# A change to a kernel

A Trainium2 kernel in Tile. Each change is traced through the code before it is run; then its result is given, and at the end why.

## The inputs

From the reference program:

~~~python
D_MODEL = 1024
BATCH = 1
SEQ = 512
DEPTH = 2
N_META = 16
CHUNK = 64
PAD = CHUNK - N_META
D_FF = 2816
EPS = 1e-6
N_MIXERS = 2
N_RET = (DEPTH + 1) // 2
N_GLA = DEPTH // 2
RET_HEADS = 4
RET_DK = D_MODEL // RET_HEADS
RET_DV = 2 * D_MODEL // RET_HEADS
RET_IN = 2 * D_MODEL + 4 * D_MODEL
ROPE_BASE = 10000.0
GLA_HEADS = 4
GLA_DK = D_MODEL // 2 // GLA_HEADS
GLA_DV = D_MODEL // GLA_HEADS
GLA_RANK = 16
GLA_TAU = 16.0
GLA_HK = GLA_HEADS * GLA_DK
GLA_HV = GLA_HEADS * GLA_DV
GLA_IN = 2 * GLA_HK + 2 * GLA_HV + GLA_RANK
kernel_name = "hybrid_retnet_gla_macaron_meta"
_drawn_inputs = setup_inputs
def setup_inputs(seed: int = 0) -> dict:
    key = jax.random.key(seed)
    ks = jax.random.split(key, 20)
    nrm = lambda k, shape, fan_in: jax.random.normal(k, shape, jnp.float32) * (fan_in ** -0.5)
    gain = lambda k, shape: 1.0 + 0.01 * jax.random.normal(k, shape, jnp.float32)
    return {
        "x": jax.random.normal(ks[0], (BATCH, SEQ, D_MODEL), jnp.float32),
        "meta_tokens": jax.random.normal(ks[1], (N_META, D_MODEL), jnp.float32),
        "norm_ffn1": gain(ks[2], (DEPTH, D_MODEL)),
        "ffn1_w_in": nrm(ks[3], (DEPTH, D_MODEL, 2 * D_FF), D_MODEL),
        "ffn1_w_out": nrm(ks[4], (DEPTH, D_FF, D_MODEL), D_FF),
        "norm_mix": gain(ks[5], (DEPTH, D_MODEL)),
        "norm_ffn2": gain(ks[6], (DEPTH, D_MODEL)),
        "ffn2_w_in": nrm(ks[7], (DEPTH, D_MODEL, 2 * D_FF), D_MODEL),
        "ffn2_w_out": nrm(ks[8], (DEPTH, D_FF, D_MODEL), D_FF),
        "ret_w_in": nrm(ks[9], (N_RET, D_MODEL, RET_IN), D_MODEL),
        "ret_head_norm": gain(ks[10], (N_RET, RET_HEADS, RET_DV)),
        "ret_w_out": nrm(ks[11], (N_RET, RET_HEADS * RET_DV, D_MODEL), RET_HEADS * RET_DV),
        "gla_w_in": nrm(ks[12], (N_GLA, D_MODEL, GLA_IN), D_MODEL),
        "gla_w_gate": nrm(ks[13], (N_GLA, GLA_RANK, GLA_HK), GLA_RANK),
        "gla_b_gate": 0.1 * jax.random.normal(ks[14], (N_GLA, GLA_HK), jnp.float32),
        "gla_head_norm": gain(ks[15], (N_GLA, GLA_HEADS, GLA_DV)),
        "gla_w_out": nrm(ks[16], (N_GLA, GLA_HV, D_MODEL), GLA_HV),
        "final_norm": gain(ks[17], (D_MODEL,)),
    }
def setup_inputs(seed=0):
    import zlib
    import numpy as np
    out = dict(_drawn_inputs(seed))
    spreads = {}
    factors = {'norm_ffn1': 6.463,
     'norm_mix': 3.266,
     'norm_ffn2': 26.076,
     'ret_head_norm': 31.301,
     'gla_b_gate': 3.061,
     'gla_head_norm': 64.0,
     'final_norm': 32.907}
    for name, (base, spread) in spreads.items():
        noise = np.random.default_rng([zlib.crc32(name.encode()), seed]).standard_normal(out[name].shape)
        drawn = base * np.exp(spread * noise) if base else spread * noise
        out[name] = __import__('jax').numpy.asarray(drawn.astype(out[name].dtype))
    for name, factor in factors.items():
        out[name] = (out[name] * factor).astype(out[name].dtype)
    return out
~~~

## The kernel

This version passes the check below. Parts that the changes do not touch are left out, as marked.

~~~python
import collections
from contextlib import ExitStack
import numpy as np
import concourse.bass as bass
import concourse.tile as tile
from concourse import mybir
from concourse._compat import with_exitstack
F32 = mybir.dt.float32
F32R = mybir.dt.float32r
I32 = mybir.dt.int32
AF = mybir.ActivationFunctionType
ALU = mybir.AluOpType
P = 128
D = 1024
KD = D // P
NM = 16
T = 528
EPS = 1e-6
NF = 22
GROUPS = ((0, 4), (4, 6), (6, 10), (10, 14), (14, 18), (18, 22))
HALVES = ((0, 264), (264, 528))
# ... lines 22 to 31 stand in the diff
AHEAD = 5
G_F1, G_MIX, G_F2, G_FIN, G_RH, G_GH, G_BG = 0, 16, 32, 48, 56, 72, 80
NG = 84
class Weights:
    UNIT = ("a11", "s2", "s1", "s3", "a12", "s4", "a22")
    FIRST = ("s2", "s1", "a11", "s3", "a12", "s4", "a22")
    def __init__(self, tc, ctx, raw_bufs=4, bufs=7):
        self.nc = tc.nc
        self.raw_pool = ctx.enter_context(tc.tile_pool(name="wraw", bufs=raw_bufs))
        self.pool = ctx.enter_context(tc.tile_pool(name="wsplit", bufs=bufs))
        self.raw_bufs, self.bufs = raw_bufs, bufs
        self.chunks, self.raw = [], {}
        self.plan, self.parts, self.sums = [], {}, {}
        self.loaded = self.done = self.split = self.taken = 0
        self.live = set()
        self.sum_pool = None
    def add(self, key, ap):
        n = ap.shape[1]
        c = len(self.chunks)
# ... lines 51 to 57 stand in the diff
            if q == "s3":
                between()
            self.plan.append((key + (q,), c, q, PW, {"s4": c, "a22": c + 1}.get(q)))
    def _load(self):
        while self.loaded < min(self.done + self.raw_bufs, len(self.chunks)):
            ap = self.chunks[self.loaded]
            t = self.raw_pool.tile([P, CW], F32, tag="raw", name=f"raw{self.loaded}")
# ... lines 65 to 68 left out
        V = self.nc.vector
# ... lines 70 to 75 left out
            a, b, op = {"s1": ("a21", "a22", V.tensor_add), "s2": ("s1", "a11", V.tensor_sub),
                        "s3": ("a11", "a21", V.tensor_sub), "s4": ("a12", "s2", V.tensor_sub)}[q]
# ... lines 78 to 90 left out
            hi = self.pool.tile([P, PW], F32R, tag="hi", name=f"whi{i}")
# ... lines 92 to 101 left out
        bufs = self.raw_bufs
# ... lines 103 to 105 left out
    def get(self, key):
        i = self.taken
        assert self.plan[i][0] == key, (self.plan[i][0], key)
        n = 1
        while len(key) == len(self.plan[i][0]) and i + n < len(self.plan) and self.plan[i + n][0] == key:
            n += 1
        self.taken += n
        self.live.update(range(i, i + n))
        self._split(i + n)
        return [(j,) + self.parts.pop(j) for j in range(i, i + n)]
    @staticmethod
    def at(w, c):
        _, hi, lo = w[c // PW]
        c %= PW
        return hi[:, c:c + P], lo[:, c:c + P]
    def fetch(self, ahead=AHEAD):
        self._split(self.taken + ahead)
    def free(self, w):
        self.live.difference_update(j for j, _, _ in w)
@with_exitstack
def trunk(ctx, tc, a):
    nc = tc.nc
    V, S, G = nc.vector, nc.scalar, nc.gpsimd
    const = ctx.enter_context(tc.tile_pool(name="const", bufs=1))
    resid = ctx.enter_context(tc.tile_pool(name="resid", bufs=1))
    upool = ctx.enter_context(tc.tile_pool(name="upool", bufs=1))
    tmp = ctx.enter_context(tc.tile_pool(name="tmp", bufs=2))
    acc = ctx.enter_context(tc.tile_pool(name="acc", bufs=2, space=bass.MemoryType.PSUM))
    W = Weights(tc, ctx)
    def plan_ffn(w_in, w_out, layer, which):
        def out(gi, ds):
            f0, f1 = GROUPS[gi]
            for d in ds:
                W.add((which, layer, "o", gi, d), w_out[layer, d, :, f0 * P:f1 * P])
        for gi, (f0, f1) in enumerate(GROUPS):
# ... lines 141 to 147 left out
            for f in range(f0, f1, 2):
                for s, o in (("g", 0), ("u", NF)):
                    mine, ds = ds[:per], ds[per:]
# ... lines 151 to 153 left out
                    out(gi - 1, mine[per // 2:])
        out(len(GROUPS) - 1, range(KD))
    def plan_ro(h):
        for dp in range(4):
            W.add(("ro", h, dp), a["ret_o"][h, dp])
    def plan_ret():
# ... lines 160 to 173 stand in the diff
        for p in range(2):
            for h in (2 * p, 2 * p + 1):
                W.add(("gq", h), a["gla_in"][h])
                if h == 0:
                    W.add(("gw",), a["gla_gate"])
                W.add(("gk", h), a["gla_in"][4 + h])
# ... lines 180 to 200 left out
    gains = const.tile([P, NG], F32, name="gains")
# ... lines 202 to 211 left out
    ones = const.tile([P, P], F32, name="ones")
# ... lines 213 to 215 left out
    uh = [upool.tile([P, T], F32R, tag=f"uh{d}", name=f"uh{d}") for d in range(KD)]
    ul = [upool.tile([P, T], F32R, tag=f"ul{d}", name=f"ul{d}") for d in range(KD)]
    rb = upool.tile([P, T], F32, tag="rb", name="rb")
    rc = upool.tile([P, 8], F32, tag="rc", name="rc")
    count = [0]
    pend = collections.deque()
    def later(n, fn):
        pend.append([n, fn])
    def hook():
        W.fetch()
        if pend:
            pend[0][0] -= 1
            if pend[0][0] <= 0:
                pend.popleft()[1]()
    def drain_pending():
        while pend:
            pend.popleft()[1]()
    def mm3(ps, lh, ll, rh, rl, start, stop, **kw):
        nc.tensor.matmul(ps, lhsT=lh, rhs=rh, start=start, stop=False, **kw)
        nc.tensor.matmul(ps, lhsT=lh, rhs=rl, start=False, stop=False, **kw)
        nc.tensor.matmul(ps, lhsT=ll, rhs=rh, start=False, stop=stop, **kw)
    other = {}
    def psum_pool(banks):
        count[0] += 1
        other["banks"], other["turn"] = banks, 0
        return tc.tile_pool(name=f"psum{count[0]}", bufs=1, space=bass.MemoryType.PSUM)
    def acc_tile(name):
        other["turn"] += 1
        if other["banks"] == 2 and other["turn"] % 3 == 0:
            return other["pool"].tile([P, 2, 512], F32, tag="acc", name=name)
        return acc.tile([P, 2, 512], F32, tag="acc", name=name)
    def bank(name):
        return other["pool"].tile([P, 512], F32, tag="bank", name=name, bufs=other["banks"])
    def proj(ps_out, w, off, nk, xh, xl, rng):
        for k in range(nk):
            mm3(ps_out, *W.at(w, off + k * P),
                xh[k][:, rng[0]:rng[1]], xl[k][:, rng[0]:rng[1]], k == 0, k == nk - 1)
# ... lines 253 to 278 stand in the diff
        t0 = min(b[0] for b in by)
        sq = tmp.tile([P, T], F32, tag="sqa", name=f"sqa_{name}", bufs=1)
        def scaled(d):
            g = gains[:, gcol + d:gcol + d + 1]
            split_scaled(uh[d][:, t0:], ul[d][:, t0:], x[d][:, t0:], g)
# ... lines 284 to 287 left out
                t = tmp.tile([P, T], F32, tag="sg", name=f"sq_{name}_{d}")
# ... lines 289 to 299 left out
        def stats():
            st = bank(f"st_{name}")
            col, first = 0, True
            cols = []
            for b0, w, nb, _ in by:
                for j in range(nb):
                    nc.tensor.matmul(st[:w, col + j:col + j + 1], lhsT=sq[:, b0 + j * w:b0 + (j + 1) * w],
                                     rhs=ones[:, 0:1], start=first, stop=b0 == by[-1][0] and j == nb - 1,
                                     skip_group_check=True)
# ... lines 309 to 317 stand in the diff
                n = m // nb
                V.tensor_tensor(dg[:w, b0:b0 + m].rearrange("p (j t) -> p j t", j=nb),
                                ident[:w, :n].unsqueeze(1).broadcast_to([w, nb, n]),
                                r.unsqueeze(2).broadcast_to([w, nb, n]), ALU.mult)
            def spread():
                for b0, w, nb, m in by:
                    bc = bank(f"bc_{name}_{b0}")
                    nc.tensor.matmul(bc[:, :m], lhsT=ones[:w, :], rhs=dg[:w, b0:b0 + m], start=True, stop=True)
                    S.copy(rb[:, b0:b0 + m], bc[:, :m])
            later(2, spread)
        feed.scaled, feed.squared, feed.gcol = scaled, squared, gcol
        return feed
    def split_scaled(hi, lo, src, by_row):
        S.activation(hi, src, AF.Copy, scale=by_row)
        V.scalar_tensor_tensor(lo, src, by_row, hi.bitcast(F32), ALU.mult, ALU.subtract)
    def pair(t, halves):
# ... lines 334 to 339 stand in the diff
        wd = a1 - a0
        with tc.tile_pool(name=f"h_{me}", bufs=10) as hp, tc.tile_pool(name=f"t_{me}", bufs=1) as tp, \
                tc.tile_pool(name=f"s_{me}", bufs=4) as sp, psum_pool(4) as pp:
            W.sum_pool = sp
            other["pool"] = pp
            th = [tp.tile([P, 4, 264], F32R, tag=f"th{k}", name=f"th{me}{k}") for k in range(4)]
            tl = [tp.tile([P, 4, 264], F32R, tag=f"tl{k}", name=f"tl{me}{k}") for k in range(4)]
            def hidden(f, hh, hl, up):
                hh.append(hp.tile([P, T], F32R, tag="hh", name=f"hh{me}{f}"))
                hl.append(hp.tile([P, T], F32R, tag="hl", name=f"hl{me}{f}"))
                split(hh[-1][:, a0:], hl[-1][:, a0:], up[:, a0:])
            def tiles(s, f):
                return tmp.tile([P, T], F32, tag={"g": "sg", "u": "hf"}[s], name=f"{s}{me}{f}")
            normed = [None] * KD
            def norm(k):
                normed[k] = hp.tile([P, T], F32, tag=("hh", "hl")[k // 4], name=f"un{me}{k}")
                V.scalar_tensor_tensor(normed[k][:, a0:], x[k][:, a0:], gains[:, gcol + k:gcol + k + 1], rb[:, a0:],
# ... lines 357 to 408 stand in the diff
                    V.tensor_mul(view(sg), o, view(rb))
                S.activation(sg[:, a0:], sg[:, a0:], AF.Silu)
                for o, view in outs["u"]:
                    V.tensor_mul(view(up), o, view(rb))
                V.tensor_mul(up[:, a0:], up[:, a0:], sg[:, a0:])
                hidden(f, hh, hl, up)
# ... lines 415 to 417 left out
            for gi, (f0, f1) in enumerate(GROUPS):
                hh, hl = [], []
                for f in range(f0, f1 if gi == 0 else f0):
                    ps, outs = {}, {}
                    for s in "gu":
# ... lines 423 to 436 left out
                        if (s, f) == (("g", 1) if late else ("u", 0)):
                            drain_pending()
# ... lines 439 to 449 left out
                for f in range(f0, f0 if gi == 0 else f1, 2):
                    sg, up = [], []
                    for s in "gu":
                        res = [tiles(s, f + i) for i in range(2)]
                        mine, todo = todo[:per], todo[per:]
                        def done(i, hf, a_, b_):
                            o = res[i][:, halves[hf][0]:halves[hf][1]]
                            if s == "g":
                                if a_ is None:
                                    S.activation(o, b_, AF.Silu)
                                else:
                                    V.tensor_add(o, a_, b_)
                                    S.activation(o, o, AF.Silu)
                            else:
                                g = sg[i][:, halves[hf][0]:halves[hf][1]]
                                if a_ is None:
                                    V.tensor_mul(o, b_, g)
# ... lines 467 to 473 stand in the diff
                            sg = res
                        else:
                            for i in range(2):
                                hidden(f + i, hh, hl, res[i])
                key = lambda d, gi=gi: (which, layer, "o", gi, d)
                if gi < len(GROUPS) - 1:
# ... lines 480 to 484 left out
    def out_steps(name, key, hh, hl, halves, scale, feed, per=1):
        nk, wd = len(hh), width(halves)
# ... lines 487 to 503 left out
        for st in out_steps(*args, **kw):
            st()
    def out_last(key, hh, hl, halves, scale):
        nk, wd = len(hh), width(halves)
        tail = 6
        sqa = [upool.tile([P, T], F32, tag=f"ul{hf}", name=f"sqf{hf}") for hf in range(2)]
        ws, ps, xg = {}, {}, {}
        out_a = a["out"].rearrange("(d p) t -> p d t", p=P)
        def evac(d, hf):
# ... lines 513 to 516 left out
            else:
                t = tmp.tile([P, T], F32, tag="hf", name=f"sqf{hf}_{d}")
                S.activation(t[:, :wd], x[d][:, r0:r1], AF.Square)
                if (d, hf) == (KD - 1, 1):
                    return t
                V.tensor_add(sqa[hf][:, :wd], sqa[hf][:, :wd], t[:, :wd])
        def gained(d):
# ... lines 524 to 530 stand in the diff
                for i in range(2):
                    d = 2 * q + i
                    V.scalar_tensor_tensor(y[:, i * wd:(i + 1) * wd], x[d][:, r0:r1], gains[:, G_FIN + d:G_FIN + d + 1], bc[:, :wd],
                                           ALU.mult, ALU.mult)
                nc.sync.dma_start(out_a[:, 2 * q:2 * q + 2, :], y.rearrange("p (b t) -> p b t", b=2))
        for d in range(KD):
# ... lines 537 to 542 left out
            for hf, (r0, r1) in enumerate(halves[:len(ps[d])]):
                proj(ps[d][hf], ws[d], 0, nk, hh, hl, (r0, r1))
                if hf == 1:
                    W.free(ws[d])
                hook()
            for hf in range(1 if d >= KD - tail else 2):
# ... lines 549 to 555 stand in the diff
            proj(ps[d][1], ws[d], 0, nk, hh, hl, (r0, r1))
            W.free(ws[d])
            hook()
            last = evac(d, 1)
            gained(d)
        drain_pending()
        drain_pending()
        yt = [acc_tile(f"yt{j}") for j in range(2)]
        def turn(d):
            for j in range(2):
                nc.tensor.transpose(yt[j][:, d // 4, (d % 4) * P:(d % 4 + 1) * P], xg[d][:, j * P:(j + 1) * P], ident)
        for d in range(KD - 2):
            turn(d)
        st = bank("st_fb")
        for i, sq in enumerate((sqa[1], last)):
            for j in range(2):
                nc.tensor.matmul(st[:, j:j + 1], lhsT=sq[:, j * P:(j + 1) * P], rhs=ones[:, 0:1],
# ... lines 573 to 581 stand in the diff
                ys = (tmp.tile([P, T], F32, tag="hf", name=f"yb{j}{b}") if j else
                      upool.tile([P, T], F32, tag=f"ul{6 + b}", name=f"yb{j}{b}"))[:, :512]
                if j == 0:
                    S.activation(ys, yt[j][:, b, :], AF.Copy, scale=r[:, j:j + 1])
                else:
# ... lines 587 to 654 stand in the diff
                        for m in range(2):
                            kh, kl = qk["k", m]
                            qh, ql = qk["q", m]
# ... lines 658 to 725 stand in the diff
            other["pool"] = pp
            masks = gp.tile([P, 7, P], I32, tag="masks", name="masks")
            nc.sync.dma_start(masks, a["lmask"])
            zh = gp.tile([P, T], F32R, tag="goh00", name="zh")
# ... lines 730 to 764 left out
            def qk_done(t, ps):
                kind, h = t[0], t[1] if len(t) > 1 else 0
                if kind == "gz":
                    drain_pending()
                    z = tmp.tile([P, T], F32, tag="hf", name="gz")
# ... lines 770 to 786 left out
            def levels(p, filler):
# ... lines 788 to 833 left out
                PF = [gp.tile([P, 2, 1280], F32R, tag=f"PF{i}", name=f"PF{i}{p}") for i in range(2)]
# ... lines 835 to 884 left out
                                    hold["ps"] = acc_tile(f"gv{p}{j}{m}")
# ... lines 886 to 895 left out
                def turn(jt):
                    t0, c = (0, 4) if jt == 0 else (NM + (jt - 1) * P, jt - 1)
                    tv = bank(f"tv{p}{jt}")
                    for j in range(2):
                        for m in range(2):
                            nc.tensor.transpose(tv[:, (2 * j + m) * P:(2 * j + m + 1) * P], vt[j, m][:, t0:t0 + P], ident)
                    split_scaled(pr["v"][0][:, jt, :], pr["v"][1][:, jt, :], tv, rc[:, c:c + 1])
# ... lines 903 to 924 left out
            def pv(p, j):
# ... lines 926 to 929 left out
                for m in range(2):
# ... lines 931 to 934 left out
                    for n, (jt, Pt, src, dst) in enumerate(todo):
                        mm3(po[:, m, dst], vh[:, jt, c], vl[:, jt, c], Pt[0][:, j, src], Pt[1][:, j, src],
                            n == 0, n == len(todo) - 1)
                ob = gp.tile([P, 2, 512], F32, tag="Pd", name=f"gob{h}")
                V.tensor_copy(ob, po)
                s2 = tmp.tile([P, T], F32, tag="sg", name=f"gs2{h}")
                s1 = tmp.tile([P, T], F32, tag="sqa", name=f"gs1{h}", bufs=1)
# ... lines 942 to 948 stand in the diff
                        V.scalar_tensor_tensor(t[:, :512], ob[:, m, :], gc, bc, ALU.mult, ALU.mult)
                        V.tensor_mul(t[:, :512], t[:, :512], pr["sg"][j, m])
                        if p == 0:
                            oh = gp.tile([P, T], F32R, tag=f"goh{j}{m}", name=f"goh{h}{m}")
                            ol = gp.tile([P, T], F32R, tag=f"gol{j}{m}", name=f"gol{h}{m}")
                        else:
                            if m == 0:
                                both = gp.tile([P, 4, T], F32R, tag=("A", "v0")[j], name=f"gohl{h}")
                            oh, ol = both[:, 2 * m, :], both[:, 2 * m + 1, :]
# ... lines 958 to 964 stand in the diff
            proj_tiles([("gz",), ("gq", 0)], qk_done)
            gates()
            proj_tiles([("gk", 0), ("gq", 1), ("gk", 1)], qk_done)
            def out_step(dp):
                og = pairs[0]["og"]
# ... lines 970 to 1036 left out
    rope = np.zeros((RH, 2, P, 2, T), f32)
# ... lines 1038 to 1061 left out
    ro = f["ret_w_out"][0].reshape(4, 4, P, 4, 2, P)
# ... lines 1063 to 1070 left out
    go = f["gla_w_out"][0].reshape(2, 4, P, 4, 2, P)
# ... lines 1072 to 1093 left out
~~~

## The check

Each version is built for the chip and then run in the instruction-level simulator with its race detector on. The run must end, and the outputs must be finite and agree with the reference within bounds. A version can fail by a data race, a semaphore race, a deadlock, NaN or inf, wrong values, a read of memory that it has not written, or a refusal by the build. The simulator fills memory that was never written with NaN and refuses most reads of bytes that still belong to an earlier tile. Tile gives a tile its slot at its first write; tiles of one tag take their slots in the order in which the code first writes them, while other ready work may be reordered; a deadlock over slots is found when the kernel is built.

## Change 1, to the kernel above

~~~diff
--- before.py
+++ after.py
@@ -22,10 +22,11 @@
 GHALVES = ((0, 272), (272, 528))
 XHALVES = ((16, 272), (272, 528))
 RH, RDV = 4, 512
-JT = 112
-JW = (112, 112, 112, 112, 80)
-CUT = 112
-BY_JT = ((0, 112, 4, 448), (448, 80, 1, 80))
+NJ = 5
+JW = (128, 128, 128, 128, 16)
+PO = (0, 528, 928, 1200, 1344, 1360)
+RB = 4
+BY_JT = ((0, 128, 4, 512), (512, 16, 1, 16))
 BY_P = ((16, 128, 4, 512), (0, 128, 1, 16))
 CW = 1024
 PW = 512
@@ -51,7 +52,7 @@
         self.chunks.append(ap)
         for o in range(0, n, PW):
             self.plan.append((key, c, o, min(PW, n - o), o + PW >= n))
-    def add_unit(self, key, ap1, ap2, order, between):
+    def add_unit(self, key, ap1, ap2, order, between=lambda: None):
         c = len(self.chunks)
         self.chunks += [ap1, ap2]
         for q in order:
@@ -160,14 +161,19 @@
         for h in range(RH):
             for j in (2 * h, 2 * h + 1):
                 W.add(("rqk", j), a["ret_in"][j])
-            if h in (1, 2):
-                plan_ro(h - 1)
             for j in (8 + 2 * h, 8 + 2 * h + 1):
                 W.add(("rqk", j), a["ret_in"][j])
+            if h:
+                plan_ro(h - 1)
             for s, o in (("rv", 16), ("rg", 32)):
-                for m in range(4):
-                    W.add((s, h, m), a["ret_in"][o + 4 * h + m])
-        plan_ro(RH - 2)
+                for m in range(0, 4, 2):
+                    c = o + 4 * h + m
+                    if h == 0 and s == "rv":
+                        W.add((s, h, m), a["ret_in"][c])
+                        W.add((s, h, m + 1), a["ret_in"][c + 1])
+                    else:
+                        W.add_unit((s, h, m), a["ret_in"][c], a["ret_in"][c + 1],
+                                   W.FIRST if h == 0 and m == 0 else W.UNIT)
         plan_ro(RH - 1)
     def plan_gla():
         W.add(("gz",), a["gla_in"][24])
@@ -253,26 +259,28 @@
     def split(hi, lo, src):
         S.copy(hi, src)
         V.tensor_sub(lo, src, hi.bitcast(F32))
-    def rsqrt_rows(sq, n, width, name, finish):
-        w = 88 if n == 264 else 128
+    def rsqrt_rows(sq, parts, width, name, finish):
+        n = sq.shape[1]
+        np_ = n // parts
+        w = 88 if n % 264 == 0 else 128
         nj = n // w
         st = bank(f"st_{name}")
         for j in range(nj):
             nc.tensor.matmul(st[:w, j:j + 1], lhsT=sq[:, j * w:(j + 1) * w], rhs=ones[:, 0:1],
                              start=(j == 0), stop=(j == nj - 1), skip_group_check=True)
-        ms = tmp.tile([P, 4], F32, tag="ms", name=f"ms_{name}")
+        ms = tmp.tile([P, 8], F32, tag="ms", name=f"ms_{name}")
         V.tensor_scalar(ms[:w, :nj], st[:w, :nj], 1.0 / width, EPS, ALU.mult, ALU.add)
-        r = tmp.tile([P, 4], F32, tag="r", name=f"r_{name}")
+        r = tmp.tile([P, 8], F32, tag="r", name=f"r_{name}")
         G.tensor_tensor(r[:w, :nj], ms[:w, :nj], half_neg[:w, :nj], ALU.pow)
-        dg = tmp.tile([P, 512], F32, tag="dg", name=f"dg_{name}", bufs=1)
+        dg = tmp.tile([P, T], F32, tag="hf", name=f"dg_{name}")
         V.tensor_tensor(dg[:w, :n].rearrange("p (j t) -> p j t", j=nj),
                         ident[:w, :w].unsqueeze(1).broadcast_to([w, nj, w]),
                         r[:w, :nj].unsqueeze(2).broadcast_to([w, nj, w]), ALU.mult)
-        def spread():
-            bc = bank(f"bc_{name}")
-            nc.tensor.matmul(bc[:, :n], lhsT=ones[:w, :], rhs=dg[:w, :n], start=True, stop=True)
-            finish(bc)
-        return spread
+        def spread(q):
+            bc = bank(f"bc_{name}{q}")
+            nc.tensor.matmul(bc[:, :np_], lhsT=ones[:w, :], rhs=dg[:w, q * np_:(q + 1) * np_], start=True, stop=True)
+            finish(bc, q)
+        return [lambda q=q: spread(q) for q in range(parts)]
     def enter(gcol, by, lag=1):
         count[0] += 1
         name = f"n{count[0]}"
@@ -309,9 +317,9 @@
                     first = False
                 cols.append(col)
                 col += nb
-            dg = tmp.tile([P, T], F32, tag="dg", name=f"dg_{name}", bufs=1)
+            dg = tmp.tile([P, T], F32, tag="hf", name=f"dg_{name}")
             for (b0, w, nb, m), c in zip(by, cols):
-                ms = tmp.tile([P, 4], F32, tag="ms", name=f"ms_{name}{c}")
+                ms = tmp.tile([P, 8], F32, tag="ms", name=f"ms_{name}{c}")
                 V.tensor_scalar(ms[:w, :nb], st[:w, c:c + nb], 1.0 / D, EPS, ALU.mult, ALU.add)
                 r = rc[:w, c:c + nb]
                 G.tensor_tensor(r, ms[:w, :nb], half_neg[:w, :nb], ALU.pow)
@@ -334,6 +342,53 @@
         return t[:, halves[0][0]:halves[1][1]].rearrange("p (b t) -> p b t", b=2)
     def width(halves):
         return halves[0][1] - halves[0][0]
+    def t_sums(pool, name, th, tl, halves, k, u1, u2):
+        (a0, a1), (b0, b1) = halves
+        wd = a1 - a0
+        t = pool.tile([P, 4, 264], F32, tag="su", name=f"tt{name}{k}")
+        V.tensor_sub(t[:, 0, :wd], u1[:, b0:b1], u1[:, a0:a1])
+        V.tensor_sub(t[:, 1, :wd], u2[:, b0:b1], t[:, 0, :wd])
+        V.tensor_sub(t[:, 2, :wd], u2[:, b0:b1], u1[:, b0:b1])
+        V.tensor_sub(t[:, 3, :wd], u2[:, a0:a1], t[:, 1, :wd])
+        split(th[k][:, :, :wd], tl[k][:, :, :wd], t[:, :, :wd])
+    def unit(key, name, first, halves, th, tl, pool, mid, done):
+        wd = width(halves)
+        ps = {b: bank(f"{b}{name}")[:, :wd] for b in "XYZ"}
+        su = pool.tile([P, 4, 264], F32, tag="su", name=f"su{name}")
+        s1, s5, u2, u3 = (su[:, i, :wd] for i in range(4))
+        started = set()
+        def quarter(q, into, what):
+            w = W.get(key + (q,))
+            for k in range(4):
+                if what[0] == "t":
+                    i = int(what[1]) - 1
+                    rh, rl = th[k][:, i, :wd], tl[k][:, i, :wd]
+                else:
+                    kk = k + 4 * (int(what[1]) - 1)
+                    r0, r1 = halves[int(what[2]) - 1]
+                    rh, rl = uh[kk][:, r0:r1], ul[kk][:, r0:r1]
+                mm3(ps[into], *W.at(w, k * P), rh, rl, k == 0 and into not in started, k == 3, skip_group_check=True)
+            started.add(into)
+            W.free(w)
+            hook()
+        for q in (W.FIRST if first else W.UNIT)[:3]:
+            quarter(q, *{"a11": ("X", "b11"), "s2": ("Y", "t2"), "s1": ("Z", "t1")}[q])
+            if q == "a11":
+                S.copy(s1, ps["X"])
+            elif q == "s1":
+                S.copy(s5, ps["Z"])
+            if q == ("a11" if first else "s2"):
+                V.tensor_add(u2, ps["Y"], s1)
+        mid()
+        quarter("s3", "Y", "t3")
+        V.tensor_add(u3, ps["Y"], s1)
+        quarter("a12", "X", "b21")
+        done(0, 0, None, ps["X"])
+        quarter("s4", "Z", "b22")
+        done(0, 1, ps["Z"], u2)
+        done(1, 1, u3, s5)
+        quarter("a22", "Y", "t4")
+        done(1, 0, ps["Y"], s1)
     def ffn(which, layer, halves, gcol, feed, late=False):
         me = f"{which}{layer}"
         (a0, a1), (b0, b1) = halves
@@ -357,52 +412,9 @@
                                        ALU.mult, ALU.mult)
                 return normed[k]
             def sums(k):
-                u1, u2 = norm(k), norm(k + 4)
-                t = tp.tile([P, 4, 264], F32, tag="tt", name=f"tt{me}{k}")
-                V.tensor_sub(t[:, 0, :wd], u1[:, b0:b1], u1[:, a0:a1])
-                V.tensor_sub(t[:, 1, :wd], u2[:, b0:b1], t[:, 0, :wd])
-                V.tensor_sub(t[:, 2, :wd], u2[:, b0:b1], u1[:, b0:b1])
-                V.tensor_sub(t[:, 3, :wd], u2[:, a0:a1], t[:, 1, :wd])
-                split(th[k][:, :, :wd], tl[k][:, :, :wd], t[:, :, :wd])
+                t_sums(tp, me, th, tl, halves, k, norm(k), norm(k + 4))
             def renorm(k, r0, r1):
                 split(uh[k][:, r0:r1], ul[k][:, r0:r1], normed[k][:, r0:r1])
-            def unit(s, f, first, mid, done):
-                ps = {b: bank(f"{b}{me}{s}{f}")[:, :wd] for b in "XYZ"}
-                su = tp.tile([P, 4, 264], F32, tag="su", name=f"su{me}{s}{f}")
-                s1, s5, u2, u3 = (su[:, i, :wd] for i in range(4))
-                started = set()
-                def quarter(q, into, what):
-                    w = W.get((which, layer, s, f, q))
-                    for k in range(4):
-                        if what[0] == "t":
-                            i = int(what[1]) - 1
-                            rh, rl = th[k][:, i, :wd], tl[k][:, i, :wd]
-                        else:
-                            kk = k + 4 * (int(what[1]) - 1)
-                            r0, r1 = halves[int(what[2]) - 1]
-                            rh, rl = uh[kk][:, r0:r1], ul[kk][:, r0:r1]
-                        mm3(ps[into], *W.at(w, k * P), rh, rl, k == 0 and into not in started, k == 3, skip_group_check=True)
-                    started.add(into)
-                    W.free(w)
-                    hook()
-                for q in (W.FIRST if first else W.UNIT)[:3]:
-                    quarter(q, *{"a11": ("X", "b11"), "s2": ("Y", "t2"), "s1": ("Z", "t1")}[q])
-                    if q == "a11":
-                        S.copy(s1, ps["X"])
-                    elif q == "s1":
-                        S.copy(s5, ps["Z"])
-                    if q == (W.FIRST if first else W.UNIT)[1 + first]:
-                        V.tensor_add(u2, ps["Y"], s1)
-                mid()
-                quarter("s3", "Y", "t3")
-                V.tensor_add(u3, ps["Y"], s1)
-                quarter("a12", "X", "b21")
-                done(0, 0, None, ps["X"])
-                quarter("s4", "Z", "b22")
-                done(0, 1, ps["Z"], u2)
-                done(1, 1, u3, s5)
-                quarter("a22", "Y", "t4")
-                done(1, 0, ps["Y"], s1)
             def evac(f, outs):
                 sg, up = tiles("g", f), tiles("u", f)
                 for o, view in outs["g"]:
@@ -467,7 +479,8 @@
                                 else:
                                     V.tensor_add(o, a_, b_)
                                     V.tensor_mul(o, o, g)
-                        unit(s, f, gi == 1 and f == f0 and s == "g", lambda: [st() for st in mine[:per // 2]], done)
+                        unit((which, layer, s, f), f"{me}{s}{f}", gi == 1 and f == f0 and s == "g", halves, th, tl, tp,
+                             lambda: [st() for st in mine[:per // 2]], done)
                         for st in mine[per // 2:]:
                             st()
                         if s == "g":
@@ -524,7 +537,7 @@
             r0, r1 = halves[1]
             xg[d] = upool.tile([P, wd], F32, tag=f"uh{d}", name=f"xg{d}")
             S.activation(xg[d], x[d][:, r0:r1], AF.Copy, scale=gains[:, G_FIN + d:G_FIN + d + 1])
-        def first_half(bc):
+        def first_half(bc, _):
             r0, r1 = halves[0]
             for q in range(4):
                 y = upool.tile([P, T], F32, tag=f"ul{2 + q}", name=f"y{q}")[:, :2 * wd]
@@ -549,7 +562,7 @@
                 evac(d, hf)
                 if hf == 1:
                     gained(d)
-        later(1, lambda: later(1, rsqrt_rows(sqa[0], wd, D, "fa", first_half)))
+        later(1, lambda: later(1, rsqrt_rows(sqa[0][:, :wd], 1, D, "fa", first_half)[0]))
         for d in range(KD - tail, KD):
             ps[d].append((bank(f"pl2_{d}") if d % 2 else acc_tile(f"pl2_{d}")[:, 0, :])[:, :wd])
             r0, r1 = halves[1]
@@ -573,9 +586,9 @@
                                  start=(i + j == 0), stop=(i == 1), skip_group_check=True)
         for d in range(KD - 2, KD):
             turn(d)
-        ms = tmp.tile([P, 4], F32, tag="ms", name="ms_fb")
+        ms = tmp.tile([P, 8], F32, tag="ms", name="ms_fb")
         V.tensor_scalar(ms[:, :2], st[:, :2], 1.0 / D, EPS, ALU.mult, ALU.add)
-        r = tmp.tile([P, 4], F32, tag="r", name="r_fb")
+        r = tmp.tile([P, 8], F32, tag="r", name="r_fb")
         G.tensor_tensor(r[:, :2], ms[:, :2], half_neg[:, :2], ALU.pow)
         for b in range(2):
             for j in range(2):
@@ -587,68 +600,109 @@
                     V.tensor_scalar(ys, yt[j][:, b, :], r[:, j:j + 1], None, ALU.mult)
                 nc.sync.dma_start(a["out_b"][j * P:(j + 1) * P, b * 512:(b + 1) * 512], ys)
     def retention(feed):
-        with tc.tile_pool(name="retp", bufs=1) as rp, psum_pool(2) as pp:
+        with tc.tile_pool(name="retp", bufs=1) as rp, tc.tile_pool(name="rets", bufs=3) as sp, psum_pool(RB) as pp:
             other["pool"] = pp
-            og = {}
+            W.sum_pool = sp
+            (a0, a1), (b0, b1) = HALVES
+            wd = a1 - a0
+            th = [rp.tile([P, 4, 264], F32R, tag=f"th{k}", name=f"rth{k}") for k in range(4)]
+            tl = [rp.tile([P, 4, 264], F32R, tag=f"tl{k}", name=f"rtl{k}") for k in range(4)]
+            og, normed, tabs = {}, [None] * KD, {}
+            def tables(h, queue):
+                for i, s in enumerate("qk"):
+                    tabs[s] = rp.tile([P, 2, T], F32, tag="ph" if s == "q" else "pl", name=f"rope{s}{h}")
+                    queue.dma_start(tabs[s], a["rope"][h, i])
+            def norm(k):
+                if k % 4 == 0:
+                    normed[k] = rp.tile([P, 4, T], F32, tag="v" + "hl"[k // 4], name=f"run{k}")
+                u = normed[k - k % 4][:, k % 4, :]
+                V.scalar_tensor_tensor(u, x[k], gains[:, G_MIX + k:G_MIX + k + 1], rb, ALU.mult, ALU.mult)
+                return u
+            def sums(k):
+                t_sums(rp, "r", th, tl, HALVES, k, norm(k), norm(k + 4))
+            def renorm(r0, r1):
+                for k in range(KD):
+                    split(uh[k][:, r0:r1], ul[k][:, r0:r1], normed[k - k % 4][:, k % 4, r0:r1])
+            def halves_of(name, i):
+                if i % 4 < 2:
+                    t = acc_tile(name)
+                    return [t[:, hf, :wd] for hf in range(2)], [(t[:, :, :wd], lambda o: pair(o, HALVES))]
+                ps = [bank(f"{name}{hf}")[:, :wd] for hf in range(2)]
+                return ps, [(ps[hf], lambda o, r=r: o[:, r[0]:r[1]]) for hf, r in enumerate(HALVES)]
             def out(h, fd=None):
                 out_proj(f"r{h}", lambda dp: ("ro", h, dp), og[h][0], og[h][1], HALVES, 1.0, fd, per=2)
-            for h in range(RH):
-                tabs, qk = {}, {}
-                for i, s in enumerate("qk"):
-                    tabs[s] = rp.tile([P, 2, T], F32, tag="rope" + s, name=f"rope{s}{h}")
-                    nc.sync.dma_start(tabs[s], a["rope"][h, i])
+            def head(h):
+                qk = {}
                 def rope(s):
-                    ps = []
+                    outs = []
                     for m in range(2):
                         w = W.get(("rqk", (0 if s == "q" else 8) + 2 * h + m))
-                        ps.append(acc_tile(f"p{s}{h}{m}"))
+                        ps, views = halves_of(f"p{s}{h}{m}", "qk".index(s) * 2 + m)
+                        outs.append(views)
                         for hf, r in enumerate(HALVES):
-                            proj(ps[m][:, hf, :264], w, 0, KD, uh, ul, r)
+                            proj(ps[hf], w, 0, KD, uh, ul, r)
                             if hf == 1:
                                 W.free(w)
                             hook()
-                    if h == 0 and s == "q":
-                        drain_pending()
                     tab = tabs[s]
-                    for c in range(2):
-                        V.tensor_mul(tab[:, c, :], tab[:, c, :], rb)
+                    if h == 0:
+                        if s == "q":
+                            drain_pending()
+                        for c in range(2):
+                            V.tensor_mul(tab[:, c, :], tab[:, c, :], rb)
                     for m, (ca, cb, op) in enumerate(((0, 1, ALU.subtract), (1, 0, ALU.add))):
                         pa = tmp.tile([P, T], F32, tag="sg", name=f"ra{s}{h}{m}")
                         pb = tmp.tile([P, T], F32, tag="hf", name=f"rb{s}{h}{m}")
-                        V.tensor_mul(pair(pa, HALVES), ps[0][:, :, :264], pair(tab[:, ca, :], HALVES))
-                        V.tensor_mul(pair(pb, HALVES), ps[1][:, :, :264], pair(tab[:, cb, :], HALVES))
+                        for t, views, c in ((pa, outs[0], ca), (pb, outs[1], cb)):
+                            for o, view in views:
+                                V.tensor_mul(view(t), o, view(tab[:, c, :]))
                         V.tensor_tensor(pa, pa, pb, op)
                         qk[s, m] = [rp.tile([P, T], F32R, tag=f"{s}{i}{m}", name=f"{s}{i}{m}_{h}") for i in range(2)]
                         split(qk[s, m][0], qk[s, m][1], pa)
-                rope("q")
-                if h in (1, 2):
-                    out(h - 1)
-                rope("k")
-                vt = []
-                for m in range(4):
-                    w = W.get(("rv", h, m))
-                    pv = acc_tile(f"pv{h}{m}")
-                    for hf, r in enumerate(HALVES):
-                        proj(pv[:, hf, :264], w, 0, KD, uh, ul, r)
-                        if hf == 1:
-                            W.free(w)
-                        hook()
-                    vt.append(rp.tile([P, T], F32, tag=f"gs{m}", name=f"vt{h}{m}"))
-                    S.copy(pair(vt[m], HALVES), pv[:, :, :264])
-                vh = rp.tile([P, 5, RDV], F32R, tag="vh", name=f"vh{h}")
-                vl = rp.tile([P, 5, RDV], F32R, tag="vl", name=f"vl{h}")
+                vt, sgs, v, sc_parts = [], [], [], []
+                def values():
+                    if h == 0:
+                        for m in range(4):
+                            w = W.get(("rv", h, m))
+                            ps, views = halves_of(f"pv{h}{m}", m)
+                            vt.append(rp.tile([P, T], F32, tag=f"gs{m}", name=f"vt{h}{m}"))
+                            for hf, r in enumerate(HALVES):
+                                proj(ps[hf], w, 0, KD, uh, ul, r)
+                                if hf == 1:
+                                    W.free(w)
+                                hook()
+                                if m == 3:
+                                    renorm(*r)
+                            for o, view in views:
+                                S.copy(view(vt[m]), o)
+                            if m < 2:
+                                sums(m + 2)
+                        return
+                    for m0 in (0, 2):
+                        vt.extend(rp.tile([P, T], F32, tag=f"gs{m0 + i}", name=f"vt{h}{m0 + i}") for i in range(2))
+                        def done(i, hf, p_, q_, m0=m0):
+                            o = vt[m0 + i][:, HALVES[hf][0]:HALVES[hf][1]]
+                            if p_ is None:
+                                S.copy(o, q_)
+                            else:
+                                V.tensor_add(o, p_, q_)
+                        unit(("rv", h, m0), f"rv{h}{m0}", False, HALVES, th, tl, rp, lambda: None, done)
                 def turn(j):
-                    j0, jw = j * JT, JW[j]
+                    if not v:
+                        v.extend(rp.tile([P, NJ, RDV], F32R, tag="v" + i, name=f"v{i}{h}") for i in "hl")
+                    j0, jw = j * P, JW[j]
                     tv = bank(f"tv{h}{j}")
                     for m in range(4):
                         nc.tensor.transpose(tv[:jw, m * P:(m + 1) * P], vt[m][:, j0:j0 + jw], ident)
-                    split_scaled(vh[:jw, j, :], vl[:jw, j, :], tv[:jw, :], rc[:jw, j:j + 1])
-                ph, pl, sgs = [], [], []
+                    if h == 0:
+                        split_scaled(v[0][:jw, j, :], v[1][:jw, j, :], tv[:jw, :], rc[:jw, j:j + 1])
+                    else:
+                        split(v[0][:jw, j, :], v[1][:jw, j, :], tv[:jw, :])
                 def score(j):
-                    j0, jw = j * JT, JW[j]
+                    if not sc_parts:
+                        sc_parts.extend(rp.tile([P, PO[-1]], F32R, tag="p" + i, name=f"p{i}{h}") for i in "hl")
+                    j0, jw = j * P, JW[j]
                     sc = acc_tile(f"sc{h}{j}")
-                    ph.append(rp.tile([P, T - j0], F32R, tag=f"ph{j}", name=f"ph{h}{j}"))
-                    pl.append(rp.tile([P, T - j0], F32R, tag=f"pl{j}", name=f"pl{h}{j}"))
                     segs = HALVES if j == 0 else ((j0, T),)
                     n = segs[0][1] - segs[0][0]
                     for b, (i0, i1) in enumerate(segs):
@@ -658,68 +712,101 @@
                             mm3(sc[:jw, b, :n], kh[:, j0:j0 + jw], kl[:, j0:j0 + jw], qh[:, i0:i1], ql[:, i0:i1],
                                 m == 0, m == 1)
                     V.tensor_mul(sc[:jw, 0, :jw], sc[:jw, 0, :jw], causal[:jw, :jw])
-                    src = sc[:jw, :len(segs), :n]
-                    dst = [t[j][:jw, :].rearrange("p (b t) -> p b t", b=len(segs)) for t in (ph, pl)]
-                    split(dst[0], dst[1], src)
-                def gate(m):
-                    w = W.get(("rg", h, m))
-                    pg = acc_tile(f"pg{h}{m}")
-                    sg = rp.tile([P, T], F32, tag=f"gs{m}", name=f"gs{h}{m}")
-                    for hf, r in enumerate(HALVES):
-                        proj(pg[:, hf, :264], w, 0, KD, uh, ul, r)
-                        if hf == 1:
-                            W.free(w)
+                    dst = [t[:jw, PO[j]:PO[j + 1]].rearrange("p (b t) -> p b t", b=len(segs)) for t in sc_parts]
+                    split(dst[0], dst[1], sc[:jw, :len(segs), :n])
+                def steps():
+                    for j in range(NJ):
+                        score(j)
+                        turn(j)
+                def gates(m0, mid, use):
+                    mine = [rp.tile([P, T], F32, tag=f"gs{m0 + i}", name=f"gs{h}{m0 + i}") for i in range(2)]
+                    def done(i, hf, p_, q_):
+                        r0, r1 = HALVES[hf]
+                        o = mine[i][:, r0:r1]
+                        if p_ is None:
+                            S.activation(o, q_, AF.Silu)
+                        else:
+                            V.tensor_add(o, p_, q_)
+                            S.activation(o, o, AF.Silu)
+                        use(m0 + i, r0, r1, o)
+                    unit(("rg", h, m0), f"rg{h}{m0}", h == 0 and m0 == 0, HALVES, th, tl, rp, mid, done)
+                    sgs.extend(mine)
+                def pv(into):
+                    sqs = tmp.tile([P, T], F32, tag="sqa", name=f"osq{h}", bufs=1)
+                    for m in range(4):
+                        po = acc_tile(f"po{h}{m}")
+                        for j in range(NJ):
+                            j0, jw = j * P, JW[j]
+                            for hf, (r0, r1) in enumerate(((0, P), (P, T))):
+                                i0 = max(r0, j0)
+                                if i0 >= r1:
+                                    continue
+                                c = slice(PO[j] + i0 - j0, PO[j] + r1 - j0)
+                                mm3(po[:, hf, i0 - r0:r1 - r0], v[0][:jw, j, m * P:(m + 1) * P],
+                                    v[1][:jw, j, m * P:(m + 1) * P], sc_parts[0][:jw, c], sc_parts[1][:jw, c],
+                                    j == 0, j == (NJ - 1 if hf else 0))
                         hook()
-                    V.tensor_mul(pair(sg, HALVES), pg[:, :, :264], pair(rb, HALVES))
-                    S.activation(sg, sg, AF.Silu)
-                    sgs.append(sg)
-                for j in range(5):
-                    score(j)
-                    turn(j)
-                for m in range(4):
-                    gate(m)
-                sqs = tmp.tile([P, T], F32, tag="sqa", name=f"osq{h}", bufs=1)
-                for m in range(4):
-                    po = acc_tile(f"po{h}{m}")
-                    for j in range(5):
-                        j0, jw = j * JT, JW[j]
-                        for hf, (r0, r1) in enumerate(((0, CUT), (CUT, T))):
-                            i0 = max(r0, j0)
-                            if i0 >= r1:
-                                continue
-                            lastj = max(jj for jj in range(5) if jj * JT < r1)
-                            mm3(po[:, hf, i0 - r0:r1 - r0],
-                                vh[:jw, j, m * P:(m + 1) * P], vl[:jw, j, m * P:(m + 1) * P],
-                                ph[j][:jw, i0 - j0:r1 - j0], pl[j][:jw, i0 - j0:r1 - j0],
-                                j == 0, j == lastj)
-                    hook()
-                    t = sqs if m == 0 else tmp.tile([P, T], F32, tag="sg", name=f"osq{h}{m}")
-                    gc = gains[:, G_RH + 4 * h + m:G_RH + 4 * h + m + 1]
-                    for hf, (r0, r1) in enumerate(((0, CUT), (CUT, T))):
-                        S.activation(t[:, r0:r1], po[:, hf, :r1 - r0], AF.Square)
-                        V.scalar_tensor_tensor(sgs[m][:, r0:r1], po[:, hf, :r1 - r0], gc, sgs[m][:, r0:r1],
+                        t = sqs if m == 0 else tmp.tile([P, T], F32, tag="sg", name=f"osq{h}{m}")
+                        for hf, r in enumerate(((0, P), (P, T))):
+                            o = po[:, hf, :r[1] - r[0]]
+                            S.activation(t[:, r[0]:r[1]], o, AF.Square)
+                            into(m, o, r)
+                        if m:
+                            V.tensor_add(sqs, sqs, t)
+                    return sqs
+                def stats(sqs, fin):
+                    for sp_ in rsqrt_rows(sqs, 2, RDV, f"ro{h}", lambda bc, q: fin(bc, *HALVES[q])):
+                        later(1, sp_)
+                def gain(m):
+                    return gains[:, G_RH + 4 * h + m:G_RH + 4 * h + m + 1]
+                def result():
+                    og[h] = [rp.tile([P, 4, T], F32R, tag="v" + i, name=f"og{i}{h}") for i in "hl"]
+                    og[h] = [[t[:, m, :] for m in range(4)] for t in og[h]]
+                rope("q")
+                if h == 0:
+                    sums(0)
+                rope("k")
+                if h:
+                    out(h - 1)
+                else:
+                    sums(1)
+                values()
+                if h < RH - 1:
+                    if h:
+                        steps()
+                    gates(0, (lambda: None) if h else steps, lambda *_: None)
+                    gates(2, lambda: None, lambda *_: None)
+                    def into(m, o, r):
+                        V.scalar_tensor_tensor(sgs[m][:, r[0]:r[1]], o, gain(m), sgs[m][:, r[0]:r[1]],
                                                ALU.mult, ALU.mult)
-                    if m:
-                        V.tensor_add(sqs, sqs, t)
-                tags = [[f"og{i}{m}" for m in range(4)] for i in range(2)]
-                if h == RH - 1:
-                    tags = [[f"{s}{i}{m}" for s in "qk" for m in range(2)] for i in range(2)]
-                og[h] = [[rp.tile([P, T], F32R, tag=tags[i][m], name=f"og{i}{h}{m}") for m in range(4)]
-                         for i in range(2)]
-                def finish(q0, q1, h=h, sgs=sgs):
-                    def fin(bc):
+                    sqs = pv(into)
+                    result()
+                    def fin(bc, q0, q1):
                         for m in range(4):
                             t = tmp.tile([P, T], F32, tag="hf", name=f"og{h}{m}{q0}")[:, :q1 - q0]
                             V.tensor_mul(t, sgs[m][:, q0:q1], bc[:, :q1 - q0])
                             split(og[h][0][m][:, q0:q1], og[h][1][m][:, q0:q1], t)
-                    return fin
-                def stats(sqs=sqs, h=h, finish=finish):
-                    for q, (q0, q1) in enumerate(HALVES):
-                        later(1, rsqrt_rows(sqs[:, q0:q1], q1 - q0, RDV, f"ro{h}{q}", finish(q0, q1)))
-                later(1, stats)
-                if h == RH - 1:
-                    out(h - 1)
-                    drain_pending()
+                    later(1, lambda: stats(sqs, fin))
+                    tables(h + 1, nc.scalar)
+                else:
+                    steps()
+                    ob = [rp.tile([P, T], F32, tag=f"q{m // 2}{m % 2}", name=f"ob{m}") for m in range(4)]
+                    def into(m, o, r):
+                        V.tensor_scalar(ob[m][:, r[0]:r[1]], o, gain(m), None, ALU.mult)
+                    sqs = pv(into)
+                    result()
+                    def fin(bc, q0, q1):
+                        for m in range(4):
+                            V.tensor_mul(ob[m][:, q0:q1], ob[m][:, q0:q1], bc[:, :q1 - q0])
+                    def use(m, r0, r1, sg):
+                        V.tensor_mul(sg, sg, ob[m][:, r0:r1])
+                        split(og[h][0][m][:, r0:r1], og[h][1][m][:, r0:r1], sg)
+                    later(1, lambda: stats(sqs, fin))
+                    gates(0, lambda: None, use)
+                    gates(2, lambda: None, use)
+            tables(0, nc.sync)
+            for h in range(RH):
+                head(h)
             out(RH - 1, feed)
     def gla(feed):
         with tc.tile_pool(name="glap", bufs=1) as gp, psum_pool(2) as pp:
@@ -942,7 +1029,7 @@
                 S.activation(s1[:, :512], ob[:, 0, :], AF.Square)
                 S.activation(s2[:, :512], ob[:, 1, :], AF.Square)
                 V.tensor_add(s1[:, :512], s1[:, :512], s2[:, :512])
-                def fin(bc):
+                def fin(bc, _):
                     for m in range(2):
                         gc = gains[:, G_GH + 2 * h + m:G_GH + 2 * h + m + 1]
                         t = tmp.tile([P, 528], F32, tag="hf", name=f"gt{h}{m}")
@@ -958,7 +1045,7 @@
                         split(oh[:, NM:], ol[:, NM:], t[:, :512])
                         pr["og"][j, m] = (oh, ol)
                 pr.setdefault("og", {})
-                return lambda: rsqrt_rows(s1, 512, 256, f"go{h}", fin)
+                return lambda: rsqrt_rows(s1[:, :512], 1, 256, f"go{h}", fin)[0]
             def run(steps):
                 for st in steps:
                     st()
~~~

### Trace

1. Hunks in order.
   - Constants: JT=112 gives way to 128-row blocks. JW ends in 16, PO holds packed score offsets, RB=4, and BY_JT is retiled.
   - `add_unit`: default `between`.
   - `plan_ret`: `plan_ro(h-1)` moves after k; rv/rg become units except rv of head 0.
   - `rsqrt_rows`: one call, several parts; ms and r are 8 wide; dg moves to tag "hf".
   - `enter`: dg to "hf", ms 8 wide.
   - `t_sums` and `unit` are hoisted out of ffn; tag "tt" becomes "su".
   - `out_last` and gla: the new signature.
   - `retention`: rewritten with pool "rets" (3 buffers), 4 banks, tables in tags ph/pl, and normalised x, v and og sharing tags vh/vl.

2. Plan against `get`. Head 0 plans q, k, rv as four plain keys, then rg m=0 FIRST and rg m=2 UNIT. Head 1 plans q, k, ro(0), rv units, rg units. Head 3 has the same shape, then ro(3). The code runs `rope("q")`, `rope("k")`, `out(h - 1)`, `values()`, gates, and finally `out(RH - 1, feed)`. `unit(("rg", h, m0), ..., h == 0 and m0 == 0, ...)` selects FIRST exactly where the plan does. The assert in `get` is therefore met.

3. Unit arithmetic. Is the changed test `q == ("a11" if first else "s2")` the old one? FIRST[2] is "a11" and UNIT[1] is "s2", so it is identical. Y receives t2 then t3 and later t4; X receives b11 then b21; Z receives t1 then b22. `started` keeps the second quarter in a bank from setting start, so it adds to the partial sum. The Trainium skill's PSUM page says that a matmul without the first flag accumulates where the bits are set, which is what X, Y and Z need; each has its own bank.

4. Normalisation in head 0. Can units read unscaled data? `sums(0)` follows rope q, whose hooks finish rb ahead of its `drain_pending()`. `sums(1)` follows rope k, and sums 2 and 3 come in `values` at m=0 and 1. At m=3 `renorm(*r)` rewrites uh columns 0:264 after their last raw projection, then 264:528 after theirs. Later projections see rb-normalised uh, and only head 0 multiplies tables by rb or scales v by rc. The v of head 0 was projected before renorm, so `rc[:jw, j:j + 1]` is its only scale; BY_JT gives columns 0..3 for 128-row blocks and column 4 for tokens 512..527. The scale is applied once everywhere.

5. Score packing. Widths T-128j are 528, 400, 272, 144, 16; running sums match PO. For j=0 the two 264-column segments fill 0:528. For j=1, n=400 fits a bank. For j=4, n=16 and jw=16. In `pv`, j=0 writes hf 0 (128 columns) and hf 1 (400 columns, source 128:528). j=1 skips hf 0 because i0=128 equals r1. j=4 reads PO[4]..PO[5] into columns 384:400. Stops fall at j=0 for hf 0 and j=4 for hf 1. Only the first 16 rows of v block 4 are read, and those are written by `turn`.

6. Shared one-slot tags, in first-write order.
   - vh/vl: normed, v0, og0, v1, and so on to og3. Normed dies at renorm, before `turn` writes v0. og0 is written in `fin`, after `pv` read v0, and read by `out(0)` before v1.
   - ph/pl: tables of h, scores of h, tables of h+1. `tables(h + 1, nc.scalar)` comes after `pv`, so the DMA waits for the score reads.
   - gs: vt is read by `turn` before `done` writes the gates. In head 0 `steps` runs as `mid`, ahead of the first `done`.
   - q00..q11: the last head's ob is written after the scores have read q.

   No tile is needed after its successor's first write, so neither a stale read nor a slot cycle arises.

7. Last head: does `use` multiply by ob before `fin` scales it? `later(1, ...)` precedes `gates(0)`. The first quarter's hook runs stats, the second spreads half 0, the third spreads half 1; the first `done` follows a12, the fifth quarter. ob is scaled in time and og3 is written after `pv`.

8. PSUM. acc takes 2 x 2 banks, the bank tag 4: eight in all. In a unit X, Y, Z take three, leaving one. Head 0's `steps` uses acc for scores and that bank for each `turn` in succession. Last-head order X, st, Y, bc0, Z: st is released once ms is computed, so Z has a slot. Rope k takes four banks, but the earlier st, bc0, bc1 are issued by hook 3 of rope q.

9. dg in "hf" (2 slots). In heads 1 and 2 dg lives from hook 1 to hook 3 while `fin` writes four hf tiles between. One slot remains, and each tile dies after its split. Even if a tile waited for dg, that release is the second spread's matmul, which needs a bank and r but no hf tile; weights of that projection were split earlier by fetch. No cycle closes.

10. rsqrt for 528: w=88, nj=6, np_=264. Half 0 covers columns j=0..2. ms and r are 8 wide. `half_neg[:w, :nj]` now spans 6 columns; its declaration is left out, so the width cannot be checked. 512 and 256 keep w=128.

11. Sum pool with 3 buffers: s1, s2, s3, s4. s1 is released after its own use, so s4 can take its slot while s2 is still held; s2 is released by s4. Three suffice, as far as the left-out `_split` lets it be followed. Fetching five ahead from ffn meets only the plain rqk entries.

12. Space, bytes per partition. retp: th/tl 33,792; vh/vl 20,480; q/k 16,896; gs 8,448; ph/pl 10,880; su 4,224: 94,720. rets at 2,048 each: 6,144. x 16,896; upool 35,936; tmp about 10,688; raw 16,384; hi/lo 28,672; visible consts about 1,900. The sum is about 211,350 against about 208 KiB. It fits narrowly, with some constants left out.

13. Operands: GpSimd touches only SBUF ms, r and half_neg. VectorE takes one PSUM input each time: `V.tensor_add(u2, ps["Y"], s1)` has s1 in SBUF, and `done(0, 1, ps["Z"], u2)` likewise. PSUM writes are fp32.

14. Weighing: no printed line shows a fault. The riskiest new access is the reuse of vh/vl by normed, v and og; it is closed by `renorm` before `turn` and `out(h - 1)` before `values()`. The residual risks are the tight SBUF sum and the unseen width of half_neg, both of which would be build refusals. The forecast is a pass.

Verdict before the run: it passes the check (chance of passing: 77 in 100).

### Result

The version passed the check.

## Why change 1 passed

A near version deadlocked:

~~~text
DeadlockException: Deadlock detected!
Tile tv00_5620 (needed by I-5621, InstMatmult from kernel.py::689) is waiting for a slot of tag 'bank' of pool 'psum5' (bufs=2); all of that tag's slots are held by Xrg00_5539, Yrg00_5540.
Tile sc02_5644 (needed by I-5645, InstMatmult from kernel.py::240) is waiting for a slot of tag 'acc' of pool 'psum5' (bufs=1); all of that tag's slots are held by Zrg00_5541.
Tile ropeq1_6013 (needed by I-6014, InstDMACopy from kernel.py::616) is waiting for a slot of tag 'ph' of pool 'retp' (bufs=1); all of that tag's slots are held by ph0_5600.
[cut]
~~~

From that version to this one (the hunks that bear on the fault; 5 others are left out):

~~~diff
--- before.py
+++ after.py
@@ -26,5 +26,5 @@
 JW = (128, 128, 128, 128, 16)
 PO = (0, 528, 928, 1200, 1344, 1360)
-RB = 2
+RB = 4
 BY_JT = ((0, 128, 4, 512), (512, 16, 1, 16))
 BY_P = ((16, 128, 4, 512), (0, 128, 1, 16))
@@ -354,7 +354,5 @@
     def unit(key, name, first, halves, th, tl, pool, mid, done):
         wd = width(halves)
-        ps = {b: bank(f"{b}{name}")[:, :wd] for b in "XYZ"[:min(3, other["banks"])]}
-        if "Z" not in ps:
-            ps["Z"] = acc_tile(f"Z{name}")[:, 0, :wd]
+        ps = {b: bank(f"{b}{name}")[:, :wd] for b in "XYZ"}
         su = pool.tile([P, 4, 264], F32, tag="su", name=f"su{name}")
         s1, s5, u2, u3 = (su[:, i, :wd] for i in range(4))
~~~

The place most likely to break was head 0's `gates(0, (lambda: None) if h else steps, lambda *_: None)`. There `steps` runs as `mid()` inside `unit`, while X, Y and Z still hold partial sums that `quarter("s3", "Y", "t3")`, `a12` into X and `s4` into Z go on to accumulate. Each `turn` in `steps` needs a slot of tag "bank".

`RB = 4` keeps it right: `psum_pool(RB)` gives four one-bank slots, X, Y and Z take three, and `tv` uses the fourth, one turn at a time. As `other["banks"]` is not 2, `acc_tile` always takes the two-slot `acc` pool. PSUM is exactly full: 2 × 2 + 4 = 8 banks.

The near version had `RB = 2` and put Z in an acc tile. Its message fits: `tv00` waits for "bank", held by Xrg00 and Yrg00, which are freed only after `mid()`. `sc02` waits for the single "acc" slot of psum5, held by Zrg00. `ropeq1`, waiting on `ph0`, is downstream: those scores are freed only after `pv`. The deciding rule, a slot stays held until its tile's last use, rests on the message and the code.

On a chip. No chip run of this version is shown, and a pass in the simulator leaves that open.

The trace in hindsight. The forecast was right. Step 8 decided it: three banks for X, Y, Z, "leaving one" for each `turn`. Step 14 nevertheless named the vh/vl reuse as riskiest, not this bank.

Step 9 counts too few heads in "In heads 1 and 2 dg lives from hook 1 to hook 3": the stats of heads 0, 1 and 2 are run by the hooks of rope q in heads 1, 2 and 3, so three heads. Its "needs a bank and r" is wrong as well: the matmul in `spread` reads `ones` and dg, while r is read earlier, when dg is built. Its conclusion stands.

The space sum of step 12 recounts correctly: 94,720 for retp and about 211,350 in all. The pass settles the doubts about space, the width of `half_neg` and the three buffers of "rets". Step 11 and the fetch remark in step 9 rested on the left-out `_split`.

To carry over. When a callback runs inside a routine that holds open PSUM accumulators, count the slots of each tag still held at that point and check that the callback's own tiles fit in what remains.
